# A change to a kernel

A Trainium2 kernel in raw Bass for eight cores. Each change is traced through the code before it is run; then its result is given, and at the end why.

## The inputs

From the reference program:

~~~python
D_MODEL = 1024
BATCH = 1
SEQ = 2048
DEPTH = 1
CHUNK = 64
EPS = 1e-6
HG_WIDTH = D_MODEL // 2
HG_DK = 128
HG_DV = 128
HG_HEADS = HG_WIDTH // HG_DK
RW_WIDTH = D_MODEL - HG_WIDTH
RW_HEAD = 64
RW_HEADS = RW_WIDTH // RW_HEAD
RW_DECAY_LORA = 64
RW_A_LORA = 64
RW_GATE_LORA = 128
RW_GN_EPS = 64e-5
HG_COLS = 4 * HG_WIDTH
RW_COLS = 3 * RW_WIDTH + RW_DECAY_LORA + RW_A_LORA + RW_GATE_LORA
IN_COLS = HG_COLS + RW_COLS
D_FF = ((8 * D_MODEL // 3 + 255) // 256) * 256
kernel_name = 'hymba_hgrn2_rwkv7_hybrid_block'
_drawn_inputs = setup_inputs
def setup_inputs(seed: int = 0) -> dict:
    key = jax.random.key(seed)
    ks = jax.random.split(key, 24)
    f32 = jnp.float32
    nrm = lambda k, shape, s: jax.random.normal(k, shape, f32) * s
    return {
        'x': jax.random.normal(ks[0], (BATCH, SEQ, D_MODEL), f32),
        'norm1_w': 1.0 + nrm(ks[1], (DEPTH, D_MODEL), 0.05),
        'w_in': nrm(ks[2], (DEPTH, D_MODEL, IN_COLS), D_MODEL ** -0.5),
        'hg_lower_bounds': nrm(ks[3], (DEPTH + 1, HG_WIDTH), 0.1),
        'hg_norm_w': 1.0 + nrm(ks[4], (DEPTH, HG_WIDTH), 0.05),
        'rw_mix': jax.random.uniform(ks[5], (DEPTH, RW_COLS), f32),
        'rw_w0': jax.random.uniform(ks[6], (DEPTH, RW_WIDTH), f32, -5.0, -0.5),
        'rw_w2': nrm(ks[7], (DEPTH, RW_DECAY_LORA, RW_WIDTH), 0.1 * RW_DECAY_LORA ** -0.5),
        'rw_a0': nrm(ks[8], (DEPTH, RW_WIDTH), 0.5),
        'rw_a2': nrm(ks[9], (DEPTH, RW_A_LORA, RW_WIDTH), 0.5 * RW_A_LORA ** -0.5),
        'rw_g2': nrm(ks[10], (DEPTH, RW_GATE_LORA, RW_WIDTH), RW_GATE_LORA ** -0.5),
        'rw_k_k': 0.85 + nrm(ks[11], (DEPTH, RW_WIDTH), 0.05),
        'rw_k_a': 1.0 + nrm(ks[12], (DEPTH, RW_WIDTH), 0.05),
        'rw_r_k': nrm(ks[13], (DEPTH, RW_HEADS, RW_HEAD), 0.1),
        'rw_ln_w': 1.0 + nrm(ks[14], (DEPTH, RW_WIDTH), 0.05),
        'rw_ln_b': nrm(ks[15], (DEPTH, RW_WIDTH), 0.02),
        'w_out': nrm(ks[16], (DEPTH, D_MODEL, D_MODEL), D_MODEL ** -0.5),
        'norm2_w': 1.0 + nrm(ks[17], (DEPTH, D_MODEL), 0.05),
        'ffn_w1': nrm(ks[18], (DEPTH, D_MODEL, D_FF), D_MODEL ** -0.5),
        'ffn_w3': nrm(ks[19], (DEPTH, D_MODEL, D_FF), D_MODEL ** -0.5),
        'ffn_w2': nrm(ks[20], (DEPTH, D_FF, D_MODEL), D_FF ** -0.5),
        'final_norm_w': 1.0 + nrm(ks[21], (D_MODEL,), 0.05),
    }
def setup_inputs(seed=0):
    import zlib
    import numpy as np
    out = dict(_drawn_inputs(seed))
    spreads = {}
    factors = {'hg_lower_bounds': 8.0,
     'hg_norm_w': 2.844,
     'rw_w2': 8.0,
     'rw_k_k': 3.921,
     'rw_k_a': 2.761,
     'rw_ln_w': 3.086,
     'rw_ln_b': 7.759,
     'norm2_w': 2.686}
    for name, (base, spread) in spreads.items():
        noise = np.random.default_rng([zlib.crc32(name.encode()), seed]).standard_normal(out[name].shape)
        drawn = base * np.exp(spread * noise) if base else spread * noise
        out[name] = __import__('jax').numpy.asarray(drawn.astype(out[name].dtype))
    for name, factor in factors.items():
        out[name] = (out[name] * factor).astype(out[name].dtype)
    return out
~~~

## The kernel

This version passes the check below. Parts that the changes do not touch are left out, as marked.

~~~python
from contextlib import ExitStack
import concourse.bass as bass
from concourse import mybir
F32 = mybir.dt.float32
F32R = mybir.dt.float32r
I32 = mybir.dt.int32
ALU = mybir.AluOpType
ACT = mybir.ActivationFunctionType
AX = mybir.AxisListType
CORES = 8
P = 128
CHUNK = 64
BLOCK = 512
# ... lines 14 to 22 left out
class Stages:
    def __init__(self, sem, names, ahead=0):
        self.sem, self.names, self.ahead, self.next = sem, names.split(), ahead, 0
    def at(self, step, name):
        return (step + self.ahead) * len(self.names) + self.names.index(name) + 1
    def one(self, name):
        assert self.names[self.next] == name, (self.names[self.next], name)
        self.next = (self.next + 1) % len(self.names)
        return 1
# ... lines 32 to 44 left out
def preparation(nc, ctx, dims, consts, A):
    W, COL = dims["W"], dims["COL"]
    U = W // P
# ... lines 48 to 108 left out
def make_masks(pool, consts, tri, made_by):
    lm, eye, mk, himask, headsel, ident = (consts[k] for k in ("lm", "eye", "mk", "himask", "headsel", "ident"))
# ... lines 111 to 148 left out
def recur(nc, dims, consts, A, S, channels, rows):
    D, T, W, OWN, COL = dims["D"], dims["T"], dims["W"], dims["OWN"], dims["COL"]
# ... lines 151 to 155 left out
    NT = T // P
    NC = T // CHUNK
# ... lines 158 to 160 left out
    H = W // 64
# ... lines 162 to 165 left out
    SLOTS = 2
# ... lines 167 to 170 left out
    lm, eye, mk, himask, headsel = (consts[k] for k in ("lm", "eye", "mk", "himask", "headsel"))
    bd = headsum
    w_in = A["w_in"]
    tiles, where = [], {}
# ... lines 175 to 219 left out
    with ExitStack() as ctx:
        def sb(name, shape, dt=F32):
            return ctx.enter_context(nc.sbuf_tensor("r_" + name, shape, dt))
        def sem(name):
            return ctx.enter_context(nc.semaphore("r_" + name))
        hT = rows.split
        raw = [rows.raw[:, i].rearrange("p (k c) -> p k c", k=KT) for i in range(SLOTS)]
        wt = [[sb(f"w_hi{i}", [P, KT, P], F32R), sb(f"w_lo{i}", [P, KT, P], F32R)] for i in range(SLOTS)]
        xt = channels
        sums, squares = sb("sums", [P, 2, BLOCK]), sb("squares", [P, 2, BLOCK])
# ... lines 230 to 234 left out
        m = {k: sb("m_" + k, [P, BLOCK + 1]) for k in "kv"}
        m_own = sb("m_own", [P, OWN + 2])
        t = {k: sb("t_" + k, [P, BLOCK]) for k in "k e1 e2 cs dm dx qq ln kk kp ak".split()}
        to = {k: sb("own_" + k, [P, OWN]) for k in "r e s".split()}
        out = {k: sb("out_" + k, [P, BLOCK]) for k in ("al", "v", "kt", "i")}
        out_own = {k: sb("out_own_" + k, [P, OWN]) for k in ("rh", "rk")}
        out_bk = sb("out_bk", [P, BC, 2, CHUNK])
        keepE, keepL = sb("keep_E", [P, 2 * U * NC]), sb("keep_L", [P, 2 * U * NC])
        own_pp, own_kp, own_qq = (xt[:, 2 * i:2 * i + 2].rearrange("p k (u t) -> p (k u) t", t=OWN) for i in range(3))
        al = [sb(f"al{i}", [P, U, P]) for i in range(2)]
# ... lines 245 to 259 stand in the diff
        ostat, orstd = st[:, 24:28], st[:, 28:32]
        def was(buf, inner):
            return buf[:, :].rearrange(f"p (a b) -> p a b", b=inner)
        rho = [was(t["k"], P), was(t["e1"], P)]
        rk_ch = was(t["e2"], P)
        hg_own = sums[:, :, :].rearrange("p k (a t) -> p (k a) t", t=P).rearrange("p (u k) t -> p u k t", k=2)
        sc_own = [out_bk[:, :, :, :].rearrange("p (c h) k t -> p c (h k) t", c=2),
                  squares[:, :, :].rearrange("p c (h t) -> p c h t", h=H)]
# ... lines 268 to 272 left out
        bank = [ctx.enter_context(nc.psum_tensor(f"r_bank{i}", [P, 512], F32)) for i in range(8)]
        b4 = [b[:, :].rearrange("p (a b) -> p a b", a=4) for b in bank]
        b8 = [b[:, :].rearrange("p (a b) -> p a b", a=8) for b in bank]
        bp = [b[:, :].rearrange("p (a b c) -> p a b c", a=4, b=2) for b in bank]
        RU, NS, HK, RY, HO = 2, 3, 4, 5, 6
# ... lines 278 to 280 left out
        half = [slice(g * U, (g + 1) * U) for g in range(2)]
        ROWS = [slice(0, 64), slice(64, 128)]
# ... lines 283 to 296 left out
        RACT = Stages(sem("rw_act"), "mk ew lw sg sq ea mv la a qq px ln inv ee dd", ahead=1)
# ... lines 298 to 303 left out
        XACT, XDVE = Stages(sem("own_rw_act"), "mr", ahead=1), Stages(sem("own_rw_dve"), "r rho rk", ahead=1)
        YACT = Stages(sem("own_hg_act"), "eq nq sq eg ng sg", ahead=1)
        YDVE = Stages(sem("own_hg_dve"), "q1 qs qt g1 gs", ahead=1)
        st_rw, st_hg = sem("stored_rw"), sem("stored_hg")
# ... lines 308 to 324 stand in the diff
        OBPOOL = Stages(sem("ob_pool"), "og", ahead=2)
        zeroed, hsc_zeroed = sem("zeroed"), sem("hsc_zeroed")
        ZEROED = 2
        F3, E3 = (k[:, :].rearrange("p (u c) -> p u c", c=NC) for k in (keepL, keepE))
# ... lines 329 to 332 left out
        def is_own(n):
            return FIRST <= n < NT
        def o(n):
            return n - FIRST
# ... lines 337 to 350 left out
        def _(sp):
# ... lines 352 to 370 left out
            def own_store(w):
# ... lines 372 to 375 left out
                elif kind == "r":
                    sp.wait_ge(XDVE.sem, XDVE.at(p, "rk"))
                    store(S["rw"], p * 6 + 1, out_own["rh"], FIRST, OT).then_inc(st_own, 16)
                    store(S["rw"], p * 6 + 5, out_own["rk"], FIRST, OT).then_inc(st_own, 16)
# ... lines 380 to 389 left out
            def project_slot(s, name):
# ... lines 391 to 403 left out
                if name == "f3":
                    sp.wait_ge(RDVE.sem, RDVE.at(s, "v"))
                    store(S["rw"], p * 6 + 4, out["v"], b * BT, BT).then_inc(st_rw, 16)
                if name == "i1":
                    sp.wait_ge(RDVE.sem, RDVE.at(s, "beta"))
                    store(S["rw"], p * 6, out["al"], b * BT, BT).then_inc(st_rw, 16)
                    sp.dma_start(S["rw"][b * BT:(b + 1) * BT, :, p * 6 + 2:p * 6 + 4, :].rearrange("t p k c -> p t (k c)"),
                                 out_bk[:, :, :, :].rearrange("p (t c) k i -> p t (c k i)", t=BT)).then_inc(st_rw, 16)
            def load_a(n):
                sp.wait_ge(st_rw, (n // BT + 1) * UNITS * 48)
                sp.wait_ge(APE.sem, APE.at(n - 1, "sc1"))
# ... lines 415 to 421 stand in the diff
                        sp.wait_ge(OAPE.sem, OAPE.at(o(n) - 1, "bonus"))
                    else:
                        project_over(sp)
                    sp.dma_start(rho[n % 2], rw[:, :, 1]).then_inc(ldO, 16)
                    sp.dma_start(rk_ch, rw[:, :, 5]).then_inc(ldO, 16)
# ... lines 427 to 430 left out
            def load_h(n):
                sp.wait_ge(st_hg, (n // BT + 1) * UNITS * 32)
                sp.wait_ge(BPE.sem, BPE.at(n - 1, "hi"))
                hg = S["hg"][n].rearrange("p (u k) t -> p u k t", k=4)
                if is_own(n):
                    if is_own(n - 1):
                        sp.wait_ge(OBPE.sem, OBPE.at(o(n) - 1, "o1"))
# ... lines 438 to 463 left out
        def _(pe):
            begin(pe, [NPE, RPE, APE, *GPE, BPE, OBPE])
# ... lines 466 to 472 stand in the diff
                    pe.wait_ge(GDVE[b].sem, GDVE[b].at(n - 1, "pfin"))
                    for u in range(U):
# ... lines 475 to 481 stand in the diff
                    last = pe.transpose(b4[0][:, u], bk_ch[:, u, 1], ident[:, :])
                last.then_inc(APE.sem, APE.one("bk1"))
            def A_bonus(n):
                pe.wait_ge(AACT.sem, AACT.at(n, "bk0"))
                for u in range(U):
                    last = mm(bank[1][:, 2 * u:2 * u + 2], rk_ch[:, u], headsel[:, :])
                last.then_inc(OAPE.sem, OAPE.one("bonus"))
            def A_scores(n, s, c):
                if c == 0:
                    pe.wait_ge(AACT.sem, AACT.at(n, "bk0"))
                    pe.wait_ge(ADVE.sem, ADVE.at(n, "bk1"))
# ... lines 493 to 508 stand in the diff
                pe.wait_ge(APOOL.sem, APOOL.at(n, f"b{l}"))
                for g in range(2):
                    if i == 0:
                        pe.wait_ge(ADVE.sem, ADVE.at(n, "t"))
                    else:
                        pe.wait_ge(GDVE[g].sem, GDVE[g].at(n, f"T{LEVELS[i - 1]}"))
                    for u in range(U):
                        for r in ROWS:
                            last = mm(ybank[g][r, u], bl[(i + 1) % 2][r, g * U + u], ts[r, g * U + u])
                    last.then_inc(GPE[g].sem, GPE[g].one(f"y{l}"))
            def A_z(n, l):
                for g in range(2):
                    pe.wait_ge(GACTS[g].sem, GACTS[g].at(n, f"Y{l}"))
                    if l == 2:
                        pe.wait_ge(ADVE.sem, ADVE.at(n, "Pi"))
# ... lines 524 to 530 left out
                    for u in range(U):
                        for r in ROWS:
                            last = mm(zbank[g][r, u], turned[r, g * U + u], other[r, g * U + u])
                    last.then_inc(GPE[g].sem, GPE[g].one(f"z{l}"))
# ... lines 535 to 580 stand in the diff
                for u in range(U):
                    last = mm(b4[HO][:, u], hg_ch[:, u, 0], hg_own[:, u, 0])
                last.then_inc(OBPE.sem, OBPE.one("hs"))
            def H_turn(src, b, s, name):
                for u in range(U):
                    last = pe.transpose(b4[b][:, u], src[:, u], ident[:, :])
                last.then_inc(s.sem, s.one(name))
            def H_o(n):
                pe.wait_ge(OBDVE.sem, OBDVE.at(o(n), "hs"))
                pe.wait_ge(BACT.sem, BACT.at(n, "hi"))
                pe.wait_ge(OBACT.sem, OBACT.at(o(n), "hg"))
                for u in range(U):
                    last = mm(b4[HO][:, u], hsc[:, u], itok[:, u], start=(u == 0), stop=False)
                last.then_inc(OBPE.sem, OBPE.one("ho"))
            def H_u(n, c):
                rows = slice(64 * c, 64 * c + 64)
                if c == 0:
                    pe.wait_ge(BACT.sem, BACT.at(n, "hi"))
                else:
                    pe.wait_ge(BDVE.sem, BDVE.at(n, "ha0"))
                for u in range(U):
                    last = mm(b4[HK][:, u], ktok[rows, u], itok[rows, u])
                last.then_inc(BPE.sem, BPE.one(f"hu{c}"))
            def H_q(n, c):
                pe.wait_ge(BPOOL.sem, BPOOL.at(n - 1 + c, f"hm{1 - c}"))
                for u in range(U):
                    last = mm(b4[HO][64 * c:64 * c + 64, u], hg_own[:, u, 0, 64 * c:64 * c + 64], hst[:, u], start=False)
                last.then_inc(OBPE.sem, OBPE.one(f"o{c}"))
# ... lines 609 to 631 left out
            def product(b, kind, u, part, parts, first=0):
# ... lines 633 to 640 left out
                for k in range(KT * part // parts, KT * (part + 1) // parts):
                    last = three_passes(pe, prod(w)[:, first:BLOCK], (wt[w % SLOTS][0][:, k], wt[w % SLOTS][1][:, k]),
# ... lines 643 to 678 left out
            def mix_slot(n, name):
                s, t_, m_ = n % 2, (n + 1) % 2, n + 1
# ... lines 681 to 702 left out
                elif name == "turn1":
                    pe.wait_ge(ldH, 16 * (n + 1))
                    pe.wait_ge(BDVE.sem, BDVE.at(n - 1, "ha1"))
# ... lines 706 to 711 left out
                elif name == "n0":
# ... lines 713 to 715 left out
                    pe.wait_ge(BACT.sem, BACT.at(n, "hk"))
                    H_turn(hg_ch[:, :, 1], HK, BPE, "hi")
                elif name == "r1":
                    B_r(n, s, 1)
                    if full:
                        pe.wait_ge(OBDVE.sem, OBDVE.at(o(n), "hs"))
                        H_turn(hg_own[:, :, 1], HO, OBPE, "hg")
# ... lines 723 to 728 left out
                elif name == "n1":
                    B_n(n, s, 1)
                    if full:
                        B_y(n, s, 1)
# ... lines 733 to 739 stand in the diff
            pe.wait_ge(*constants)
            norm_sums(0)
            pe.wait_ge(loaded_c, 32)
# ... lines 743 to 750 left out
        def _(act):
            begin(act, [rows.HI, NHI, LACT, RACT, HACT, XACT, YACT, AACT, *GACTS, BACT, OBACT])
            act.preload_act_table_set(ONE_SET)
            ahead = [0]
            def copy(dst, src, s, name, scale=1.0):
                act.activation(dst, src, ACT.Copy, scale=scale).then_inc(s.sem, s.one(name))
# ... lines 757 to 775 left out
                act.activation(e, e, ACT.Ln, bias=column(prm, COL["one"])).then_inc(s.sem, s.one(ln))
# ... lines 777 to 795 left out
            def hi(b, j):
# ... lines 797 to 939 left out
            def mix_slot(n, name):
                s, t_, m_ = n % 2, (n + 1) % 2, n + 1
                ahead, now, full = m_ < NT, n >= 0, is_own(n)
                if ahead:
                    if name == "turn":
                        act.wait_ge(APE.sem, APE.at(m_, "v"))
                        act.wait_ge(BPE.sem, BPE.at(m_ - 2, "n1"))
# ... lines 947 to 964 stand in the diff
                    return
                if name == "r0":
                    act.wait_ge(BPE.sem, BPE.at(n, "r0"))
# ... lines 968 to 999 stand in the diff
                    act.activation(sq.rearrange("p (a b c) -> p a b c", a=4, b=2), ry[:, :, :, :], ACT.Square)\
                       .then_inc(OBACT.sem, OBACT.one("sq"))
                elif name == "z8":
                    act.wait_ge(OBDVE.sem, OBDVE.at(o(n), "vs"))
                    rsqrt(rstd, vstat, 64, column(prm, COL["gneps"]), ("rl", "re"), o(n), OBACT)
                elif name == "y16":
                    act.wait_ge(OBPE.sem, OBPE.at(o(n), "o1"))
                    act.wait_ge(OBDVE.sem, OBDVE.at(o(n), "vs"))
                    act.activation(sq, bank[HO][:, :], ACT.Square).then_inc(OBACT.sem, OBACT.one("sqo"))
                elif name == "z16":
                    act.wait_ge(OBDVE.sem, OBDVE.at(o(n), "os"))
                    act.wait_ge(OBDVE.sem, OBDVE.at(o(n) - 1, "on"))
                    rsqrt(orstd, ostat, P, column(prm, COL["eps"]), ("ol", "oe"), o(n), OBACT)
# ... lines 1013 to 1018 left out
            for n in range(-LEAD, NT):
                for name, ps in slots(n):
# ... lines 1021 to 1024 left out
                    if name == "z32" and FIRST - 1 <= n < NT - 1:
                        act.wait_ge(PROD.sem, PROD.at(NW - 1, "w"))
                        rows.split_hi(act, n - FIRST + 1, rows.raw)
        @block.vector
        def _(dve):
            begin(dve, [rows.LO, NSC, NLO, LDVE, RDVE, HDVE, XDVE, YDVE, ADVE, *GDVE, BDVE, OBDVE])
            ahead = [0]
            def tt(dst, a, b, op, s, name):
                dve.tensor_tensor(dst, a, b, op).then_inc(s.sem, s.one(name))
            def scores(n, t, c):
                dve.wait_ge(APE.sem, APE.at(n, f"sc{c}"))
# ... lines 1036 to 1048 stand in the diff
                dve.wait_ge(GDVE[g].sem, GDVE[g].at(n, f"T{l}"))
            def TP(n, l):
                for g in range(2):
                    T_(n, l, g)
                    dve.transpose(pb[:, half[g]], ts[:, half[g]]).then_inc(GDVE[g].sem, GDVE[g].one(f"P{l}"))
            def state(n, c):
# ... lines 1055 to 1064 stand in the diff
                dve.wait_ge(BPE.sem, BPE.at(n, f"hu{c}"))
                dve.wait_ge(BPOOL.sem, BPOOL.at(n - 1 + c, f"hm{1 - c}"))
                tt(hst[:, :, :], hst[:, :, :], b4[HK], ALU.add, BDVE, f"ha{c}")
            def total(dst, src, name):
                dve.tensor_reduce(dst, src, AX.X, ALU.add).then_inc(OBDVE.sem, OBDVE.one(name))
            ry8 = ry[:, :, :, :].rearrange("p a b c -> p (a b) c")
# ... lines 1071 to 1079 left out
            def unshift(dst, src, c, mm_, s, stage):
                dve.scalar_tensor_tensor(out=dst, in0=src, scalar=column(prm, COL["omm"] + c), in1=mm_,
                                         op0=ALU.mult, op1=ALU.add).then_inc(s.sem, s.one(stage))
            def one_plus(e, s, stage):
                dve.tensor_scalar(e, e, 1.0, None, ALU.add).then_inc(s.sem, s.one(stage))
# ... lines 1085 to 1098 left out
            def scale(b, j):
                dve.wait_ge(NSQ.sem, NSQ.at(b, "rstd"))
                for k in (2 * j, 2 * j + 1):
                    last = dve.scalar_tensor_tensor(out=xt[:, k], in0=xt[:, k], scalar=column(prm, COL["nw1"] + k),
                                                    in1=rstds[:, :], op0=ALU.mult, op1=ALU.mult)
                last.then_inc(NSC.sem, NSC.one(f"x{j}"))
# ... lines 1105 to 1145 left out
            def project_slot(s, name):
# ... lines 1147 to 1182 left out
                    dve.wait_ge(RACT.sem, RACT.at(s, "mk"))
# ... lines 1184 to 1226 left out
                elif name == "i2":
# ... lines 1228 to 1230 left out
                    dve.tensor_scalar(out["kt"][:, :], t["e1"][:, :], column(prm, COL["noml"] + p), column(prm, COL["oml"] + p),
                                      ALU.mult, ALU.add).then_inc(HDVE.sem, HDVE.one("kf"))
                    dve.wait_ge(HACT.sem, HACT.at(s, "lf"))
                    dve.wait_ge(RACT.sem, RACT.at(s, "ee"))
                    dve.tensor_tensor_scan(t["cs"][:, :], resets[:, :], t["dx"][:, :], 0.0, ALU.mult, ALU.add)\
# ... lines 1236 to 1244 left out
            def mix_slot(n, name):
                s, t_, m_ = n % 2, (n + 1) % 2, n + 1
                ahead, now, full = m_ < NT, n >= 0, is_own(n)
                if ahead:
                    if name == "r0" and is_own(m_):
                        if m_ == FIRST:
                            project_over(dve)
                            dve.memset(hsc, 0.0).then_inc(hsc_zeroed, 1)
# ... lines 1253 to 1259 stand in the diff
                        dve.wait_ge(APE.sem, APE.at(m_, "bk1"))
                        dve.wait_ge(BPE.sem, BPE.at(m_ - 2, "n1"))
                        dve.tensor_copy(bk[t_][:, 1], bank[0][:, :]).then_inc(ADVE.sem, ADVE.one("bk1"))
                    elif name == "sc0":
# ... lines 1264 to 1270 stand in the diff
                        dve.wait_ge(ADVE.sem, ADVE.at(m_, "Pm"))
                        tt(pst[:, :, :], pst[:, :, :], eye[:, :].unsqueeze(1).broadcast_to([P, H, 64]), ALU.add, ADVE, "Pi")
                        dve.wait_ge(ADVE.sem, ADVE.at(m_, "Pi"))
                        dve.transpose(ts[:, :, :], pst[:, :, :]).then_inc(ADVE.sem, ADVE.one("t"))
                    elif name in ("z2", "z4", "z8"):
                        TP(m_, int(name[1:]))
                    elif name == "z16":
                        for g in range(2):
                            T_(m_, 16, g)
                            dve.transpose(pst[:, half[g]], ts[:, half[g]]).then_inc(GDVE[g].sem, GDVE[g].one("pst"))
                    elif name == "z32":
                        dve.wait_ge(BPE.sem, BPE.at(m_ - 2, "u1"))
                        for g in range(2):
                            dve.wait_ge(GPE[g].sem, GPE[g].at(m_, "z32"))
                            dve.wait_ge(GDVE[g].sem, GDVE[g].at(m_, "pst"))
                            tt(pf[t_][:, half[g]], pst[:, half[g]], zbank[g], ALU.subtract, GDVE[g], "pfin")
# ... lines 1287 to 1298 left out
                if name == "sc0":
                    dve.wait_ge(hsc_zeroed, 1)
                    dve.wait_ge(OBPE.sem, OBPE.at(o(n), "hs"))
                    dve.wait_ge(OBPE.sem, OBPE.at(o(n) - 1, "ho"))
                    dve.copy_predicated(hsc, himask[:, :].unsqueeze(1).broadcast_to([P, U, P]), b4[HO])\
                       .then_inc(OBDVE.sem, OBDVE.one("hs"))
                elif name == "y4":
                    dve.wait_ge(OBACT.sem, OBACT.at(o(n), "ysb"))
# ... lines 1307 to 1356 left out
        def _(pool):
# ... lines 1358 to 1364 left out
            for z in (nst, hst):
# ... lines 1366 to 1369 left out
            def tt(dst, a, b, op, s, name):
                pool.tensor_tensor(dst, a, b, op).then_inc(s.sem, s.one(name))
            def level(n, i):
                tt(bl[i % 2][:, :, :], at[:, :, :], lm[:, i].unsqueeze(1).broadcast_to([P, H, 64]), ALU.mult, APOOL, f"b{1 << i}")
                pool.wait_ge(APOOL.sem, APOOL.at(n, f"b{1 << i}"))
            def factors(n):
# ... lines 1376 to 1379 left out
                tt(F3[:, :, 2 * n:2 * n + count], F3[:, :, 2 * n:2 * n + count], E3[:, :, 2 * n + 1:2 * n + 1 + count], ALU.mult,
                   BPOOL, "FF")
# ... lines 1382 to 1390 stand in the diff
            def front(mm_, c, own, n, before, after):
                pool.wait_ge(own.sem, own.at(n - 1, after))
# ... lines 1393 to 1397 left out
            def add_squares(b, j):
                pool.wait_ge(NSQ.sem, NSQ.at(b, f"s{j}"))
                tt(sums[:, :, :], sums[:, :, :], squares[:, :, :], ALU.add, NADD, f"a{j}")
                pool.wait_ge(NADD.sem, NADD.at(b, f"a{j}"))
                if j == PAIRS - 1:
                    tt(sums[:, 0], sums[:, 0], sums[:, 1], ALU.add, NADD, "a")
            def project_slot(s, name):
# ... lines 1405 to 1428 left out
                elif name == "f2":
# ... lines 1430 to 1435 left out
                    pool.tensor_scalar(t["kp"][:, :], t["e2"][:, :], column(prm, COL["k_a"] + p), column(prm, COL["omka"] + p),
                                       ALU.mult, ALU.add).then_inc(RPOOL.sem, RPOOL.one("t"))
# ... lines 1438 to 1448 left out
            def mix_slot(n, name):
                s, t_, m_ = n % 2, (n + 1) % 2, n + 1
                ahead, now, full = m_ < NT, n >= 0, is_own(n)
# ... lines 1452 to 1464 stand in the diff
                    elif name == "y8":
                        hm(n, 1)
                        pool.wait_ge(BPOOL.sem, BPOOL.at(n, "hm1"))
                if name == "r0" and is_own(m_):
                    pool.wait_ge(loaded_o, 48)
                    pool.wait_ge(OADVE.sem, OADVE.at(o(m_), "bv"))
                    flat = bv[t_].rearrange("p a b c -> p (a b c)")
                    tt(flat, flat, lnb[:, :], ALU.add, OAPOOL, "bv")
# ... lines 1473 to 1479 stand in the diff
                        level(m_, 2)
                    elif name in ("y2", "y4", "y8"):
# ... lines 1482 to 1484 left out
                if full:
                    if name == "z32":
                        pool.wait_ge(OBDVE.sem, OBDVE.at(o(n), "on"))
                        pool.wait_ge(OBACT.sem, OBACT.at(o(n), "hg"))
                        tt(oh[:, o(n), 0:W].rearrange("p (a b) -> p a b", a=U), oh[:, o(n), 0:W].rearrange("p (a b) -> p a b", a=U),
# ... lines 1490 to 1514 left out
        before = q - 1 if q < self.EARLY else q - 2
# ... lines 1516 to 1527 left out
def feed(nc, dims, consts, A, own, rows, out):
    D, DF, OT, COL = dims["D"], dims["F"], dims["OWN"] // P, dims["COL"]
    KT = D // P
    G = rows.G
    GROUPS = DF // G
# ... lines 1533 to 1536 left out
    OUTS = KT // GT
    ROWS = OUTS + GROUPS
    with ExitStack() as ctx:
        def sb(name, shape, dt=F32):
            return ctx.enter_context(nc.sbuf_tensor("f_" + name, shape, dt))
        def sem(name):
            return ctx.enter_context(nc.semaphore("f_" + name))
        RAW = 2
        x, hrow = sb("x", [P, OT, D]), sb("hrow", [P, OT, D])
        hT = [sb(f"hT_{k}", [P, KT, OT * P], F32R) for k in ("hi", "lo")]
# ... lines 1547 to 1549 left out
        up = [[sb(f"up_{k}{i}", [P, KT, 2, G], F32R) for k in ("hi", "lo")] for i in range(2)]
        dn = rows.place
        silu, prod = sb("silu", [P, 2, G]), sb("prod", [P, 2, G])
        mid = [sb(f"mid_{k}", [P, GT, OT * P], F32R) for k in ("hi", "lo")]
        norm_row, norm2_row = own["spare"]
        stat, stat2 = sb("stat", [P, 2 * OT]), sb("stat2", [P, 2 * OT])
        bank = [ctx.enter_context(nc.psum_tensor(f"f_bank{i}", [P, BLOCK], F32)) for i in range(8)]
# ... lines 1557 to 1668 left out
        def _(act):
# ... lines 1670 to 1695 left out
            def hi(g, i):
# ... lines 1697 to 1785 left out
def hymba(nc, A, out):
    D, T = A["x_t"].shape
    OWN = T // CORES
    W = D // 2
    U = W // P
# ... lines 1791 to 1796 left out
    NT = T // P
# ... lines 1798 to 1802 left out
    S = {
        "rw": nc.dram_tensor("s_rw", (NT, P, U * 6, P), F32).ap(),
        "hg": nc.dram_tensor("s_hg", (NT, P, U * 4, P), F32).ap(),
        "sdg": nc.dram_tensor("s_sdg", (OWN // P, P, 1, P), F32).ap(),
    }
    with ExitStack() as ctx:
        def sb(name, shape, dt=F32):
            return ctx.enter_context(nc.sbuf_tensor(name, shape, dt))
# ... lines 1811 to 1814 left out
        rows = Rows(nc, ctx, D)
# ... lines 1816 to 1820 left out
def kernel(**inputs):
# ... lines 1822 to 1826 left out
    _, T, D = x.shape
# ... lines 1828 to 1840 left out
    for c in range(CORES):
        rows = _np.zeros_like(x[0])
# ... lines 1843 to 1846 left out
~~~

## The check

Each version is built for the chip and then run in the instruction-level simulator with its race detector on. The run must end, and the outputs must be finite and agree with the reference within bounds. A version can fail by a data race, a semaphore race, a deadlock, NaN or inf, wrong values, a read of memory that it has not written, or a refusal by the build. The simulator fills memory that was never written with NaN and refuses most reads of bytes that still belong to an earlier tile.

## Change 1, to the kernel above

~~~diff
--- before.py
+++ after.py
@@ -245,15 +245,16 @@
         bk_ch, v_ch, hg_ch = sb("bk_ch", [P, U, 2, P]), sb("v_ch", [P, U, P]), sb("hg_ch", [P, U, 2, P])
         bk = [sb(f"bk{i}", [P, 2, W]) for i in range(2)]
         uv = [sb(f"uv{i}", [P, 2, U, 2, 64]) for i in range(2)]
-        sc = [sb(f"sc{i}", [P, 2, H, 64]) for i in range(2)]
+        sc = [sb(f"sc{i}", [P, 2, U, 64]) for i in range(2)]
         pf = [sb(f"pf{i}", [P, H, 64]) for i in range(2)]
         at = sb("at", [P, H, 64])
         bl = [sb(f"bl{i}", [P, H, 64]) for i in range(2)]
         pb = sb("pb", [P, H, 64])
         ts, pst, ys = sb("ts", [P, H, 64]), sb("pst", [P, H, 64]), sb("ys", [P, H, 64])
-        nst, hst, fb = sb("nst", [P, U, P]), sb("hst", [P, U, P]), sb("fb", [P, U, P])
+        nst, hst = sb("nst", [P, U, 64]), sb("hst", [P, U, P])
         ktok, itok = sb("ktok", [P, U, P]), sb("itok", [P, U, P])
         ry = sb("ry", [P, U, 2, 64])
+        rneg = ry[:, :, :, :].rearrange("p a b c -> p (a b) c")
         bon = sb("bon", [P, H])
         st = sb("stats", [P, 8 * 4])
         ystat, vstat, rstd = st[:, 0:8], st[:, 8:16], st[:, 16:24]
@@ -308,17 +309,17 @@
         st_own = sem("stored_own")
         ldA, ldH, ldO, ldQ, ldG = sem("loaded_a"), sem("loaded_hg"), sem("loaded_own_a"), sem("loaded_own_hg"), sem("loaded_gate")
         APE = Stages(sem("a_pe"), "v bk0 bk1 sc0 sc1", ahead=2)
-        AACT = Stages(sem("a_act"), "v0 v1 bk0 at00 at01 at10 at11", ahead=2)
-        ADVE = Stages(sem("a_dve"), "bk1 sc00 sc01 sc10 sc11 Pm Pi t", ahead=2)
+        AACT = Stages(sem("a_act"), "v00 v01 v10 v11 bk0 at0 at1", ahead=2)
+        ADVE = Stages(sem("a_dve"), "bk1 sc0 sc1 Pm Pi t", ahead=2)
         APOOL = Stages(sem("a_pool"), " ".join(f"b{l}" for l in LEVELS), ahead=2)
         GPE = [Stages(sem(f"g{g}_pe"), " ".join(f"y{l} z{l}" for l in LEVELS), ahead=2) for g in range(2)]
         GACTS = [Stages(sem(f"g{g}_act"), "Y2 Y4 Y8 Y16 Y32", ahead=2) for g in range(2)]
         GDVE = [Stages(sem(f"g{g}_dve"), "T2 P2 T4 P4 T8 P8 T16 pst pfin", ahead=2) for g in range(2)]
         OAPE, OADVE, OAPOOL = Stages(sem("oa_pe"), "bonus"), Stages(sem("oa_dve"), "bon bv"), Stages(sem("oa_pool"), "bv")
         BPE = Stages(sem("b_pe"), "r0 hk u0 n0 hi r1 u1 hu0 n1 hu1", ahead=2)
-        BACT = Stages(sem("b_act"), "R0 hk U0 hi R1 U1", ahead=2)
+        BACT = Stages(sem("b_act"), "R0 hk U00 U01 hi R1 U10 U11", ahead=2)
         BDVE = Stages(sem("b_dve"), "a0 m0 ha0 a1 m1 ha1", ahead=2)
-        BPOOL = Stages(sem("b_pool"), "FF F0 F1 hm0 hm1", ahead=2)
+        BPOOL = Stages(sem("b_pool"), "FF hm0 hm1", ahead=2)
         OBPE = Stages(sem("ob_pe"), "q0 hs y0 q1 hg ho o0 y1 gate o1", ahead=2)
         OBACT = Stages(sem("ob_act"), "hg ysb sq rl re sqo ol oe", ahead=2)
         OBDVE = Stages(sem("ob_dve"), "hs sm ymu vs yn os yw yb gy on", ahead=2)
@@ -415,7 +416,9 @@
                 sp.wait_ge(BPE.sem, BPE.at(n - 2, "r1"))
                 rw = S["rw"][n].rearrange("p (u k) t -> p u k t", k=6)
                 sp.dma_start(al[n % 2][:, :, :], rw[:, :, 0]).then_inc(ldA, 16)
-                sp.dma_start(bk_ch[:, :, :, :], rw[:, :, 2:4]).then_inc(ldA, 16)
+                sp.dma_start(bk_ch[ROWS[1], :, :, :], rw[ROWS[1], :, 2:4]).then_inc(ldA, 16)
+                for k in range(2):
+                    sp.dma_start(bk_ch[ROWS[0], :, :, ROWS[1 - k]], rw[ROWS[0], :, 2:4, ROWS[k]]).then_inc(ldA, 16)
                 sp.dma_start(v_ch[:, :, :], rw[:, :, 4]).then_inc(ldA, 16)
                 if is_own(n):
                     if n > FIRST:
@@ -466,7 +469,7 @@
             def mm(out, lhs, rhs, start=True, stop=True):
                 return pe.matmul(out, lhs, rhs, start=start, stop=stop, skip_group_check=True)
             def A_turn(n):
-                pe.wait_ge(ldA, 48 * (n + 1))
+                pe.wait_ge(ldA, 80 * (n + 1))
                 if is_own(n):
                     pe.wait_ge(ldO, 32 * (o(n) + 1))
                 for b, src, name in ((0, v_ch, "v"), (1, bk_ch[:, :, 0], "bk0")):
@@ -475,7 +478,7 @@
                         last = pe.transpose(b4[b][:, u], src[:, u], ident[:, :])
                     last.then_inc(APE.sem, APE.one(name))
             def A_turn1(n):
-                pe.wait_ge(AACT.sem, AACT.at(n, "v1"))
+                pe.wait_ge(AACT.sem, AACT.at(n, "v11"))
                 if is_own(n):
                     pe.wait_ge(OADVE.sem, OADVE.at(o(n), "bv"))
                 for u in range(U):
@@ -493,16 +496,17 @@
                     if is_own(n):
                         pe.wait_ge(OADVE.sem, OADVE.at(o(n), "bon"))
                 else:
-                    pe.wait_ge(ADVE.sem, ADVE.at(n, "sc01"))
-                    pe.wait_ge(AACT.sem, AACT.at(n, "at01"))
+                    pe.wait_ge(ADVE.sem, ADVE.at(n, "sc0"))
+                    pe.wait_ge(AACT.sem, AACT.at(n, "at0"))
                 t = slice(c * 64, c * 64 + 64)
                 for u in range(U):
                     for par in range(2):
                         rows = slice(64 * par, 64 * par + 64)
                         for r in ROWS:
-                            last = mm(b4[par][r, u, 0:64], bk_ch[rows, u, c, r], al[s][rows, u, t])
+                            held = b4[0 if r == rows else 1]
+                            last = mm(held[r, u, 0:64], bk_ch[rows, u, c, r], al[s][rows, u, t])
                             if is_own(n):
-                                last = mm(b4[par][r, u, 64:128], bk_ch[rows, u, c, r], rho[s][rows, u, t])
+                                last = mm(held[r, u, 64:128], bk_ch[rows, u, c, r], rho[s][rows, u, t])
                 last.then_inc(APE.sem, APE.one(f"sc{c}"))
             def A_y(n, l):
                 i = LEVELS.index(l)
@@ -535,46 +539,54 @@
             def B_r(n, s, c):
                 t = slice(c * 64, c * 64 + 64)
                 if c == 0:
-                    pe.wait_ge(AACT.sem, AACT.at(n, "v1"))
-                    pe.wait_ge(ADVE.sem, ADVE.at(n, "sc11"))
+                    pe.wait_ge(AACT.sem, AACT.at(n, "v11"))
+                    pe.wait_ge(ADVE.sem, ADVE.at(n, "sc1"))
                     if is_own(n - 1):
                         pe.wait_ge(OBDVE.sem, OBDVE.at(o(n - 1), "gy"))
                 else:
-                    pe.wait_ge(BACT.sem, BACT.at(n, "U0"))
-                for h in range(H):
-                    mm(bp[RU][t, h // 2, h % 2], sc[s][64:128, c, (h % 2) * U + h // 2], uv[s][64:128, c, h // 2, h % 2],
-                       start=(h == 0), stop=False)
+                    pe.wait_ge(BACT.sem, BACT.at(n, "U01"))
+                for u in range(U):
+                    for par in range(2):
+                        mm(b8[RU][ROWS[1 - par], u], sc[s][ROWS[par], c, u], uv[s][ROWS[par], c, u, par], start=(u == 0), stop=False)
                 pe.wait_ge(BDVE.sem, BDVE.at(n - 1 + c, f"m{1 - c}"))
                 for u in range(U):
-                    last = mm(b4[RU][t, u], al[s][:, u, t], nst[:, u], start=False)
+                    for par in range(2):
+                        last = mm(b8[RU][ROWS[1 - par], u], al[s][ROWS[par], u, t], nst[ROWS[par], u], start=False)
                 last.then_inc(BPE.sem, BPE.one(f"r{c}"))
                 if is_own(n):
                     pe.wait_ge(OBACT.sem, OBACT.at(o(n) - 1, "ysb"))
+                    if c == 1:
+                        pe.wait_ge(OBPE.sem, OBPE.at(o(n), "y0"))
                     for u in range(U):
-                        last = mm(b4[RY][t, u], rho[s][:, u, t], nst[:, u], start=(u == 0), stop=False)
+                        for par in range(2):
+                            mm(b8[RY][ROWS[1 - par], c * U + u], sc_own[s][ROWS[par], c, U + u], uv[s][ROWS[par], c, u, par],
+                               start=(u == 0), stop=False)
+                            last = mm(b8[RY][ROWS[1 - par], c * U + u], rho[s][ROWS[par], u, t], nst[ROWS[par], u],
+                                      start=False, stop=False)
                     last.then_inc(OBPE.sem, OBPE.one(f"q{c}"))
             def B_u(n, s, c):
                 pe.wait_ge(BACT.sem, BACT.at(n, f"R{c}"))
                 for g in range(2):
                     pe.wait_ge(GDVE[g].sem, GDVE[g].at(n, "pfin"))
-                for h in range(H):
-                    last = mm(bp[RU][0:64, h // 2, h % 2], pf[s][64 * c:64 * c + 64, (h % 2) * U + h // 2],
-                              ry[64 * c:64 * c + 64, h // 2, h % 2])
+                for u in range(U):
+                    for r in ROWS:
+                        last = mm(b8[RU][r, U + u], pf[s][r, c * U + u], rneg[r, c * U + u])
                 last.then_inc(BPE.sem, BPE.one(f"u{c}"))
             def B_n(n, s, c):
-                pe.wait_ge(BACT.sem, BACT.at(n, f"U{c}"))
+                pe.wait_ge(BACT.sem, BACT.at(n, f"U{c}1"))
                 pe.wait_ge(ADVE.sem, ADVE.at(n, "bk1"))
                 pe.wait_ge(AACT.sem, AACT.at(n, "bk0"))
                 if c == 1:
                     pe.wait_ge(BDVE.sem, BDVE.at(n, "a0"))
                 for u in range(U):
-                    last = mm(b4[NS][:, u], bk[s][:, c, u * P:(u + 1) * P], uv[s][:, c, u])
+                    for par in range(2):
+                        last = mm(b8[NS][ROWS[par], u], bk[s][:, c, u * P + 64 * par:u * P + 64 * par + 64], uv[s][:, c, u, par])
                 last.then_inc(BPE.sem, BPE.one(f"n{c}"))
             def B_y(n, s, c):
-                t = slice(c * 64, c * 64 + 64)
-                for h in range(H):
-                    last = mm(bp[RY][t, h // 2, h % 2], sc_own[s][:, c, (h % 2) * U + h // 2], uv[s][:, c, h // 2, h % 2],
-                              start=False)
+                for u in range(U):
+                    for par in range(2):
+                        last = mm(b8[RY][ROWS[1 - par], c * U + u], sc_own[s][ROWS[1 - par], c, u], uv[s][ROWS[1 - par], c, u, par],
+                                  start=False)
                 last.then_inc(OBPE.sem, OBPE.one(f"y{c}"))
             def H_scores(n):
                 pe.wait_ge(OBDVE.sem, OBDVE.at(o(n) - 1, "on"))
@@ -733,7 +745,7 @@
                     H_u(n, 1)
                 elif name == "y4" and full:
                     pe.wait_ge(loaded_o, 48)
-                    pe.wait_ge(BACT.sem, BACT.at(n, "U1"))
+                    pe.wait_ge(BACT.sem, BACT.at(n, "U11"))
                     mm(bank[RU][:, :], sdg, g2[:, :]).then_inc(OBPE.sem, OBPE.one("gate"))
                 elif name == "z4" and full:
                     H_q(n, 1)
@@ -947,18 +959,17 @@
                         if is_own(m_ - 2):
                             act.wait_ge(OBPE.sem, OBPE.at(o(m_ - 2), "y1"))
                         for c in range(2):
-                            copy(uv[t_][64:128, c], bp[0][64 * c:64 * c + 64], AACT, f"v{c}")
+                            for par in range(2):
+                                copy(uv[t_][ROWS[par], c, :, par], bp[0][ROWS[c], :, par], AACT, f"v{c}{par}")
                         act.wait_ge(APE.sem, APE.at(m_, "bk0"))
                         copy(bk[t_][:, 0], bank[1][:, :], AACT, "bk0")
                     elif name == "sc0":
                         act.wait_ge(APOOL.sem, APOOL.at(m_ - 1, "b32"))
-                        for g in range(2):
-                            act.wait_ge(APE.sem, APE.at(m_, "sc0"))
-                            copy(at[0:64, half[g]], b4[g][0:64, :, 0:64], AACT, f"at0{g}")
+                        act.wait_ge(APE.sem, APE.at(m_, "sc0"))
+                        copy(at[:, half[0]], b4[1][:, :, 0:64], AACT, "at0")
                     elif name == "sc1":
-                        for g in range(2):
-                            act.wait_ge(APE.sem, APE.at(m_, "sc1"))
-                            copy(at[64:128, half[g]], b4[g][0:64, :, 0:64], AACT, f"at1{g}")
+                        act.wait_ge(APE.sem, APE.at(m_, "sc1"))
+                        copy(at[:, half[1]], b4[1][:, :, 0:64], AACT, "at1")
                     elif name[0] == "y":
                         Y(m_, int(name[1:]))
                 if not now:
@@ -968,32 +979,37 @@
                     act.wait_ge(BPE.sem, BPE.at(n - 1, "u1"))
                     if is_own(n - 1):
                         act.wait_ge(OBDVE.sem, OBDVE.at(o(n - 1), "gy"))
-                    copy(ry[0:64], bp[RU][0:64], BACT, "R0", -1.0)
+                    copy(rneg[:, half[0]], b8[RU][:, 0:U], BACT, "R0", -1.0)
                 elif name == "turn1":
                     act.wait_ge(BPE.sem, BPE.at(n, "hk"))
                     act.wait_ge(BPE.sem, BPE.at(n - 1, "hu1"))
                     copy(ktok[:, :, :], b4[HK], BACT, "hk")
                 elif name == "u0":
                     act.wait_ge(BPE.sem, BPE.at(n, "u0"))
-                    copy(uv[s][0:64, 0], bp[RU][0:64], BACT, "U0")
+                    for par in range(2):
+                        copy(uv[s][ROWS[1 - par], 0, :, par], b8[RU][ROWS[1 - par], U:2 * U], BACT, f"U0{par}")
                 elif name == "n0":
                     act.wait_ge(BPE.sem, BPE.at(n, "hi"))
                     copy(itok[:, :, :], b4[HK], BACT, "hi")
                 elif name == "r1":
                     act.wait_ge(BPE.sem, BPE.at(n, "r1"))
-                    copy(ry[64:128], bp[RU][64:128], BACT, "R1", -1.0)
+                    copy(rneg[:, half[1]], b8[RU][:, 0:U], BACT, "R1", -1.0)
                     if full:
                         act.wait_ge(OBPE.sem, OBPE.at(o(n), "hg"))
                         act.wait_ge(OBPOOL.sem, OBPOOL.at(o(n) - 1, "og"))
                         copy(gtok, b4[HO], OBACT, "hg")
                 elif name == "u1":
                     act.wait_ge(BPE.sem, BPE.at(n, "u1"))
-                    copy(uv[s][0:64, 1], bp[RU][0:64], BACT, "U1")
+                    for par in range(2):
+                        copy(uv[s][ROWS[1 - par], 1, :, par], b8[RU][ROWS[1 - par], U:2 * U], BACT, f"U1{par}")
                 if not full:
                     return
                 if name == "n1":
                     act.wait_ge(OBPE.sem, OBPE.at(o(n), "y1"))
-                    copy(ry[:, :, :, :], bp[RY], OBACT, "ysb")
+                    for par in range(2):
+                        act.activation(ry[ROWS[0], :, par], b8[RY][ROWS[1 - par], 0:U], ACT.Copy)
+                    act.activation(ry[ROWS[1], :, 0], b8[RY][ROWS[1], U:2 * U], ACT.Copy)
+                    copy(ry[ROWS[1], :, 1], b8[RY][ROWS[0], U:2 * U], OBACT, "ysb")
                 elif name == "z4":
                     act.wait_ge(OBDVE.sem, OBDVE.at(o(n), "ymu"))
                     act.wait_ge(OBDVE.sem, OBDVE.at(o(n) - 1, "os"))
@@ -1036,13 +1052,12 @@
                 dve.wait_ge(BPE.sem, BPE.at(n - 2, "r1"))
                 if is_own(n - 2):
                     dve.wait_ge(OBPE.sem, OBPE.at(o(n - 2), "y1"))
-                for g in range(2):
-                    dve.wait_ge(AACT.sem, AACT.at(n, f"at{c}{g}"))
-                    if is_own(n):
-                        dve.tensor_tensor(sc_own[t][:, c, half[g]], b4[g][:, :, 64:128],
-                                          mk[:, 1].unsqueeze(1).broadcast_to([P, U, 64]), ALU.mult)
-                    tt(sc[t][:, c, half[g]], b4[g][:, :, 0:64], mk[:, 0].unsqueeze(1).broadcast_to([P, U, 64]), ALU.mult,
-                       ADVE, f"sc{c}{g}")
+                if is_own(n):
+                    dve.wait_ge(AACT.sem, AACT.at(n, f"at{c}"))
+                    upto = mk[:, 1].unsqueeze(1).broadcast_to([P, U, 64])
+                    dve.tensor_tensor(sc_own[t][:, c, half[0]], b4[1][:, :, 64:128], upto, ALU.mult)
+                    dve.tensor_tensor(sc_own[t][:, c, half[1]], b4[0][:, :, 64:128], upto, ALU.mult)
+                tt(sc[t][:, c], b4[0][:, :, 0:64], mk[:, 0].unsqueeze(1).broadcast_to([P, U, 64]), ALU.mult, ADVE, f"sc{c}")
             def T_(n, l, g):
                 dve.wait_ge(GPE[g].sem, GPE[g].at(n, f"z{l}"))
                 tt(ts[:, half[g]], ts[:, half[g]], zbank[g], ALU.subtract, GDVE[g], f"T{l}")
@@ -1055,10 +1070,11 @@
                 dve.wait_ge(BPE.sem, BPE.at(n, f"n{c}"))
                 if is_own(n):
                     dve.wait_ge(OBPE.sem, OBPE.at(o(n), f"q{c}"))
-                tt(nst[:, :, :], nst[:, :, :], b4[NS], ALU.add, BDVE, f"a{c}")
+                tt(nst[:, :, :], nst[:, :, :], b8[NS][:, 0:U], ALU.add, BDVE, f"a{c}")
                 dve.wait_ge(BDVE.sem, BDVE.at(n, f"a{c}"))
-                dve.wait_ge(BPOOL.sem, BPOOL.at(n, f"F{c}"))
-                tt(nst[:, :, :], nst[:, :, :], fb[:, :, :], ALU.mult, BDVE, f"m{c}")
+                dve.wait_ge(BPOOL.sem, BPOOL.at(n, "FF"))
+                tt(nst[:, :, :], nst[:, :, :], F3[:, 0:U, 2 * n + c:2 * n + c + 1].broadcast_to([P, U, 64]), ALU.mult,
+                   BDVE, f"m{c}")
             def add_h(n, c):
                 if is_own(n):
                     dve.wait_ge(OBPE.sem, OBPE.at(o(n), f"o{c}"))
@@ -1253,7 +1269,7 @@
                         dve.wait_ge(OAPE.sem, OAPE.at(o(m_), "bonus"))
                         dve.tensor_copy(bon[:, :], bank[1][:, 0:H]).then_inc(OADVE.sem, OADVE.one("bon"))
                         dve.wait_ge(OADVE.sem, OADVE.at(o(m_), "bon"))
-                        dve.wait_ge(AACT.sem, AACT.at(m_, "v1"))
+                        dve.wait_ge(AACT.sem, AACT.at(m_, "v11"))
                         tt(bv[t_].rearrange("p a b c -> p (a b) c"), b8[0],
                            bon[:, :].unsqueeze(2).broadcast_to([P, H, 64]), ALU.mult, OADVE, "bv")
                     elif name == "turn1":
@@ -1264,7 +1280,7 @@
                         scores(m_, t_, 0)
                     elif name == "sc1":
                         scores(m_, t_, 1)
-                        dve.wait_ge(AACT.sem, AACT.at(m_, "at11"))
+                        dve.wait_ge(AACT.sem, AACT.at(m_, "at1"))
                         for g in range(2):
                             dve.wait_ge(GDVE[g].sem, GDVE[g].at(m_ - 1, "pfin"))
                         tt(pst[:, :, :], at[:, :, :], lm[:, 0].unsqueeze(1).broadcast_to([P, H, 64]), ALU.mult, ADVE, "Pm")
@@ -1382,9 +1398,6 @@
                 pool.wait_ge(BPOOL.sem, BPOOL.at(n, "FF"))
             def factor(n, c):
                 return F3[:, :, 2 * n + c:2 * n + c + 1]
-            def fb_(n, c):
-                tt(fb[:, :, :], bd[:, :].unsqueeze(1).broadcast_to([P, U, P]), factor(n, c)[:, 0:U].broadcast_to([P, U, P]),
-                   ALU.mult, BPOOL, f"F{c}")
             def hm(n, c):
                 pool.wait_ge(BDVE.sem, BDVE.at(n, f"ha{c}"))
                 tt(hst[:, :, :], hst[:, :, :], factor(n, c)[:, U:2 * U].broadcast_to([P, U, P]), ALU.mult, BPOOL, f"hm{c}")
@@ -1452,13 +1465,6 @@
                 if now:
                     if name == "turn":
                         factors(n)
-                        pool.wait_ge(BDVE.sem, BDVE.at(n - 1, "m1"))
-                        fb_(n, 0)
-                        pool.wait_ge(BPOOL.sem, BPOOL.at(n, "F0"))
-                    elif name == "sc1":
-                        pool.wait_ge(BDVE.sem, BDVE.at(n, "m0"))
-                        fb_(n, 1)
-                        pool.wait_ge(BPOOL.sem, BPOOL.at(n, "F1"))
                     elif name == "n1":
                         hm(n, 0)
                         pool.wait_ge(BPOOL.sem, BPOOL.at(n, "hm0"))
@@ -1473,7 +1479,7 @@
                     pool.wait_ge(OAPOOL.sem, OAPOOL.at(o(m_), "bv"))
                 if ahead:
                     if name == "r1":
-                        pool.wait_ge(AACT.sem, AACT.at(m_, "at11"))
+                        pool.wait_ge(AACT.sem, AACT.at(m_, "at1"))
                         for g in range(2):
                             pool.wait_ge(GPE[g].sem, GPE[g].at(m_ - 1, "y32"))
                         level(m_, 1)
~~~

### Trace

1. Hunks in order.
- Buffers: `sc` becomes [P,2,U,64], `nst` [P,U,64], `fb` goes, `rneg` is a [P,8,64] view of `ry`.
- Stages: AACT gets `v00..v11 bk0 at0 at1`; ADVE gets `sc0 sc1`; BACT gets `U00 U01`, `U10 U11`; BPOOL loses `F0 F1`.
- `load_a`: `bk_ch` arrives in three DMAs, the lower half with the beta and k halves swapped; the `ldA` wait becomes 80.
- `A_scores`: banks 0 and 1 chosen by `r == rows`.
- `B_r`, `B_u`, `B_n`, `B_y`: 64-row matmuls into banks RU, NS, RY.
- ACT: copies of v, `at`, R, U, ysb. DVE: `scores`, `state`. Pool: `fb_` and its waits removed.

2. DMA count. `al` 1, `bk_ch` 1+2, `v_ch` 1: 5 × 16 = 80 per n, against `80 * (n + 1)`. At n=0 the wait is 80, at n=15 it is 1280. Each asks for everything issued so far on `ldA`, so none can pass on part of a later load. Lower rows 0:64 are filled by both k, upper rows by the first DMA: all of `bk_ch` is written. As written, the source of the split loads has four dims (64, U, 2, 64; strides 3072, 768, 128, 1). The last dim is a contiguous 256 B run, and the partition is dim 0. Whether the builder takes four dims is not shown by any printed line, and the Trainium skill does not say it must refuse; this stays a residual risk.

3. Layout. Plane c of `bk_ch` holds (beta | k) by the store `p t (c k i)`. After the swap, channels 0:64 (par 0) hold (k | beta) and channels 64:128 (par 1) hold (beta | k). In `A_scores`, par 0 with r=0:64 goes to `b4[0]` and is k; r=64:128 goes to `b4[1]` and is beta. Par 1 with r=64:128 goes to `b4[0]`, k; r=0:64 goes to `b4[1]`, beta. So bank 0 holds k on rows `ROWS[par]`, and bank 1 holds beta on `ROWS[1-par]`.

4. Do two row tiles meet in one bank and quadrant there? Bank 0 rows r come only from row tile r, and bank 1 rows r only from the other. One row tile per bank × quadrant here, which is enough for the rule on row tiles in the Trainium skill (PSUM page). Every `mm` starts and stops, so cleared bits harm no sum. The c=1 call waits `sc0` and `at0`, which cover both readers.

5. DVE `scores` no longer waits for `at` when n is not own. It then reads only bank 0, while ACT reads only bank 1, so there is no bank conflict. For an own n it waits `at{c}` before reading `b4[1]`. `Pm` still waits `at1`. PE reuse of both banks follows `t` in `A_y`, and `t` follows sc1, at1, Pm on DVE. `A_turn` waits `pfin` of n-1, later still. Closed.

6. Values of `B_r`. `sc[ROWS[par], c, u]` is k, and `uv[ROWS[par], c, u, par]` is v, written by the copies `v{c}{par}`. Then `al[ROWS[par]]` times `nst[ROWS[par]]`, the diagonal head block. Output is rows `ROWS[1-par]`, column block u. The mask `mk[:, 0]` is now needed on rows 0:64, which old `B_r` did not read. The lines that build it are left out; the old code multiplied all 128 rows by it and so read those bytes, but their values are not shown.

7. Start flags in RU. u=0, par=0 clears rows 64:128; u=0, par=1 clears rows 0:64. For u=1..3 no start is set, the bits are clear, and the product overwrites. The `al` pass then adds where the bits are set. Could the par=1 clear spoil par=0? The zero region covers only the written quadrants, so no.

8. `B_u` reads `rneg[r, c*U+u]` and `pf[r, c*U+u]`. `at` half c comes from `b4[1]`, so head par of chunk c lies on rows `1-par` at index c*U+u, and R on rows `1-par` likewise. They match. Output goes to columns U+u, row tile r to rows r, where `B_r` used the other row tile; `R{c}` stands between them. `B_r(1)` waits `U01`. `B_r(0)` of n+1 is behind PE's own wait `U11` in `B_n(n,1)`. The U01 and U11 counts include the par 0 copy. Closed.

9. `B_n`: `uv[:, c, u, par]` has v on `ROWS[par]` and u on `ROWS[1-par]`. The transposed `bk` for par 0 has k on 0:64 and beta on 64:128; for par 1 the reverse. Both pair correctly. NS blocks 0..U-1 are full on both row halves before `a{c}` reads `b8[NS][:, 0:U]`. c=1 waits `a0`; the next n's c=0 is behind `m1`.

10. RY. q0 writes blocks 0..3, q1 blocks 4..7. q1's start at u=0 clears the bits of the whole bank on its quadrants, so y0 must be over: `pe.wait_ge(OBPE.sem, OBPE.at(o(n), "y0"))` does that, and the order `q0 hs y0 q1` places y0 earlier on PE, so no self-deadlock. That wait also separates y0's row tile 1-par from q1's row tile par. y{c} after q{c} also switches row tile: `B_n` first waits `U{c}1`, which needs u{c} complete, and u{c} is issued after q{c}. The TensorE page says matmuls end in program order, so q{c} is over. y accumulates on bits set by q. sc_own index u is beta and U+u is k, matching `scores`.

11. `ysb`: chunk 0 goes to rows 0:64 from rows `ROWS[1-par]` of blocks 0..3, chunk 1 to rows 64:128 from blocks 4..7; all four (chunk, par) pieces are covered. Only the last copy increments, and the page gives ScalarE a strict FIFO queue. It writes all of `ry`, aliased by `rneg`: u1 has been read, since y1 follows `U11`. R0 of n+1 waits u1 of n and `gy` of n. R1's half is also free by then.

12. Removed Pool block. The waits on m1(n-1) and m0(n) guarded only `fb`. DVE now reads `F3[:, 0:U, 2n+c]` after `FF` of n; other n write other columns. `FF hm0 hm1` matches the issue order turn, n1, y8. In `state`, a{c} and q{c} precede the write of `nst`, so PE reads are finished.

13. Buffer reuse with the moved reads. `sc` is freed by r1 of n-2. `sc_own` is now also read by q, but y1 of n-2 comes later than q1 on PE. `uv` is freed by n1 and y1. `nst` is zeroed in lines left out, through a loop over `(nst, hst)`, before its first read.

14. Weighing. No fault follows from the printed lines. The riskiest new access is the q1 start in RY beside the y0 partial sums, closed by the wait on y0. What remains is the unseen `mk` rows 0:64 and the four-dim source of the swapped load. The forecast is a pass.

Verdict before the run: it passes the check (chance of passing: 77 in 100).

### Result

The version passed the check. It also gave the right result on a Trainium2 chip.

## Why change 1 passed

A near version failed with a data race:

~~~text
PsumBankConflict: PSUM bank conflict (core 0): PE WRITE(r_bank5) and the earlier PE WRITE(r_bank5) both use PSUM bank 5, partitions 64-95, and nothing orders them: the earlier instruction is PE instruction #6359 and engine PE is only synchronized with PE instructions through #6352. PSUM collision: two Tensor Engine matmuls from different row tiles (stationary operands at SBUF partitions 64 and 0, tiling mode 64x64) write the same PSUM bank quadrant (partitions 64-127 and 64-127) without ordering. The PE array runs different row tiles of one tiling mode concurrently; on trn2 this is NRT error 1004 (PSUM_COLLISION) at 4 or more fp32 columns per matmul and silently wrong sums at 1-2 columns.
[cut]
~~~

From that version to this one:

~~~diff
--- before.py
+++ after.py
@@ -556,4 +556,6 @@
                 if is_own(n):
                     pe.wait_ge(OBACT.sem, OBACT.at(o(n) - 1, "ysb"))
+                    if c == 1:
+                        pe.wait_ge(OBPE.sem, OBPE.at(o(n), "y0"))
                     for u in range(U):
                         for par in range(2):
~~~

It holds because writes from different row tiles into one quadrant of a bank are kept apart. The weak spot is bank RY (5). `B_y` takes its stationary operand from `sc_own[s][ROWS[1 - par], c, u]` and `q{c}` from `sc_own[s][ROWS[par], c, U + u]`, yet both write `b8[RY][ROWS[1 - par], c * U + u]`. For par 0 that is row tile 64 for y0 and row tile 0 for q1, both writing partitions 64-127.

Different columns do not help: the PSUM page and the message both state the rule per bank and quadrant.

The kept line is `pe.wait_ge(OBPE.sem, OBPE.at(o(n), "y0"))`. The near version lacks it. Its earlier waits, `U01` and `m0`, reach back only through u0 and n0, both issued before y0. The message fits: bank 5, stationary partitions 64 and 0, quadrant overlap 64-127. The added wait only puts q1, and what PE issues after it, behind y0, and with it the check passes; so the pair is y0 with q1.

Within a chunk, the change from q to y is covered by the `U{c}1` wait in `B_n`, since u{c} is issued after q{c}. From tile to tile the `ysb` wait covers it.

The trace in hindsight. The forecast was right. Step 10 decided it: it names the missing order between y0 and q1, gives the row tiles as 1-par and par, and quotes the wait the near version lacks. The reason that steps 10 and 14 put first, the bits that q1's start clears, is not what the message reports; the row tiles are.

Step 12 is false in one clause, "a{c} and q{c} precede the write": a{c} is itself the first write of `nst`. The waits before it are n{c} and, for own tiles, q{c}; the conclusion stands. Step 1 is loose in calling `B_n` a 64-row matmul: its operands still span all 128 partitions, and only its output is 64 rows.

The counts hold: 80 per tile, 1280 at n=15, strides 3072, 768, 128, 1. Steps 2 and 6 left doubts on the four-dim source and on `mk` rows 0:64; the pass and the correct chip result settle both. Step 5 (`ybank`) and step 12 (`count` in `factors`) leaned on left-out lines.

To carry over. When a change splits 128-row matmuls into 64-row tiles, list each PSUM bank's writers by stationary start partition, and require a completion wait or an explicit drain between different row tiles of one tiling mode writing the same quadrant, even on different columns and even though both are in PE program order.
